# A change to a kernel

A Trainium2 kernel in raw Bass. Each change is traced through the code before it is run; then its result is given, and at the end why.

## The inputs

From the reference program:

~~~python
D_MODEL = 1024
BATCH = 1
SEQ = 256
DEPTH = 2
GRID_W = 64
D_GROUP = 256
N_GROUPS = 4
D_MIX = N_GROUPS * D_GROUP
HEAD_DIM = 64
CONV_A_WIDTH = 31
CONV_B_WIDTH = 3
SWA_Q_HEADS = D_GROUP // HEAD_DIM
SWA_KV_HEADS = 2
SWA_WINDOW = 128
SWA_BLOCK = 128
NA_HEADS = D_GROUP // HEAD_DIM
NA_KH_MAX = 8
NA_KW = 16
ROPE_THETA = 10000.0
EPS = 1e-6
NEG_INF = -1e30
SPLIT_SIZES = (
    D_GROUP, D_GROUP, D_GROUP,
    D_GROUP, D_GROUP, D_GROUP, D_GROUP,
    SWA_Q_HEADS * HEAD_DIM, SWA_KV_HEADS * HEAD_DIM,
    SWA_KV_HEADS * HEAD_DIM, D_GROUP,
    NA_HEADS * HEAD_DIM, NA_HEADS * HEAD_DIM,
    NA_HEADS * HEAD_DIM, D_GROUP,
)
D_IN = sum(SPLIT_SIZES)
D_MIX_2 = D_MODEL
FOX_WIDTH = D_MIX_2 // 4
DIL_WIDTH = D_MIX_2 // 4
HGRN_WIDTH = D_MIX_2 // 2
FOX_HEADS = FOX_WIDTH // HEAD_DIM
DIL_HEADS = DIL_WIDTH // HEAD_DIM
HGRN_EXPAND = 128
HGRN_HEADS = HGRN_WIDTH // HGRN_EXPAND
HGRN_VDIM = HGRN_WIDTH // HGRN_HEADS
HGRN_FDIM = HGRN_HEADS * HGRN_EXPAND
def setup_inputs(seed=0):
    out = dict(first_inputs(seed))
    for name, value in second_inputs(seed + 1).items():
        if name != "x":
            out[name + "_2"] = value
    return out
def setup_inputs(seed=0):
    import zlib
    import numpy as np
    out = dict(_drawn_inputs(seed))
    spreads = {}
    factors = {'conv_a_b': 4.641,
     'ln_a_g': 3.039,
     'ln_a_b': 8.0,
     'swa_sink': 8.0,
     'na_rpb': 5.955,
     'ffn1_norm_2': 4.644,
     'mix_norm_2': 4.104,
     'hgrn_lower_bounds_2': 31.968,
     'hgrn_out_norm_2': 22.678,
     'ffn2_norm_2': 5.581,
     'final_norm_2': 8.283}
    for name, (base, spread) in spreads.items():
        noise = np.random.default_rng([zlib.crc32(name.encode()), seed]).standard_normal(out[name].shape)
        drawn = base * np.exp(spread * noise) if base else spread * noise
        out[name] = jnp.asarray(drawn.astype(out[name].dtype))
    for name, factor in factors.items():
        out[name] = (out[name] * factor).astype(out[name].dtype)
    return out
~~~

## The kernel

This version passes the check below. Parts that the changes do not touch are left out, as marked.

~~~python
from contextlib import ExitStack
import numpy as np
import concourse.bass as bass
from concourse import mybir
F32 = mybir.dt.float32
F32R = mybir.dt.float32r
I32 = mybir.dt.int32
U8 = mybir.dt.uint8
ACT = mybir.ActivationFunctionType
ALU = mybir.AluOpType
X = mybir.AxisListType.X
P = 128
D = 1024
S = 256
KT = D // P
NT = S // P
DEPTH = 2
G = 256
HD = 64
NH = 4
TAPS_A = 31
TAPS_B = 3
PAD_A = TAPS_A // 2
GRID_W = 64
GRID_ROWS = S // GRID_W
RPB_ROWS = 15
RPB_COLS = 31
NA_KW = 16
F = 2816
FT = F // P
RING = 3
EPS = 1e-6
NEG = -1e30
SCALE = HD ** -0.5
LB_FLOOR = 1e-30
LN_SPLIT = 2.0 ** -60
LN_HALF = float(np.log(0.5))
COLS_1 = {n: i * G for i, n in enumerate(
    ["a_u", "a_v", "a_z", "b_b", "b_c", "b_x", "b_z", "c_q", "c_kv", "c_z", "d_q", "d_k", "d_v", "d_z"])}
ORDER_1 = ["a_u", "a_v", "c_q", "c_kv", "d_q", "d_k", "d_v", "c_z", "d_z", "b_c", "b_x", "b_b", "b_z", "a_z"]
WOUT_1 = [2, 3, 1, 0]
FF_COL = 3 * G
COLS_2 = {"fq": 0, "fk": G, "fv": 2 * G, "dq": 3 * G + 4, "dk": 4 * G + 4, "dv": 5 * G + 4}
for _i, _n in enumerate(["hq0", "hq1", "hf0", "hf1", "hi0", "hi1", "hg0", "hg1"]):
    COLS_2[_n] = 6 * G + 4 + _i * G
ORDER_2 = ["hf0", "hf1", "hq0", "hq1", "fq", "fk", "dq", "dk", "fv", "dv", "hi0", "hi1", "hg0", "hg1"]
WOUT_2 = [0, 1, 2, 3]
NPROJ = 14
NWOUT = 4
LAYER_1 = NPROJ + NWOUT
FFN = FT + FT // 2
LAYER_2 = 2 * FFN + NPROJ + NWOUT
BASE_2 = DEPTH * LAYER_1
SLOTS = BASE_2 + DEPTH * LAYER_2
FFN_TURNS = (FT // 2 - 1) // 2
DVE_TAPS_AT = {2: 3, 3: 3, 4: 2, 5: 2, 6: 3, 8: 2, 9: 2, 10: 2, 11: 1}
DVE_TAPS = sum(DVE_TAPS_AT.values())
PROD_RING = 5
CHUNKS = [4, 4, 4, 5, 5, 5, 5, 5, 4]
POOL_TAPS = [(1, j) for j in range(TAPS_A)] + [(0, j) for j in range(DVE_TAPS, TAPS_A)]
TAP_PRODS = len(POOL_TAPS) - 1
PRODS = TAP_PRODS + 4
assert sum(CHUNKS) == TAP_PRODS
GATES_1 = 5
GATES_2 = 4
SC_1, SC_2 = 7, 7
LV_2 = 5
HORDER = [0, 2, 1, 3]
AUX_1 = 9
AUX_ORDER_2 = (["gate", "diag0", "diag1"]
               + [f"{kind}{i}" for i in range(6, 13) for kind in ("level", "turn", "out")
                  if kind == "level" or (kind == "turn" and i in (7, 8)) or (kind == "out" and i >= 9)]
               + ["flip", "cross", "ho0", "ho1", "hn0", "hn1"])
AUX_2 = len(AUX_ORDER_2)
AUX_IX_2 = {n: i for i, n in enumerate(AUX_ORDER_2)}
NORMS = DEPTH + 3 * DEPTH
GAINS = NORMS + 2
PROJ_2 = 2 * FT + NPROJ
PJ_OF = [l * NPROJ for l in range(DEPTH)]
for _l in range(DEPTH):
    PJ_OF += [DEPTH * NPROJ + _l * PROJ_2 + _q for _q in (0, FT, FT + NPROJ)]
LAST_ORDER = [0, 2, 1, 3]
A_CW, A_CB, A_LG, A_LB, A_BW, A_ROWS = 0, 62, 64, 66, 68, 74
B_HN, B_LB, B_ROWS = 0, 4, 8
B_A, B_L1M, B_C1, B_KS, B_ALL = 8, 12, 16, 20, 24
C_ID, C_ROT1, C_SWAP, C_ROT2, C_COS, C_SIN, C_SWA, C_FOX, C_DIL, C_FREQ, C_FXB, NCONST = (
    0, 128, 256, 384, 512, 768, 1024, 1536, 2048, 2560, 2562, 2574)
FXR = 16
FX_TMP, FX_HI, FX_SIGN, FX_ONE, FX_SCALE, FX_BIAS = 0, 1, 2, 3, 4, 8
LEVELS = 7
DIAGONAL, UPPER, MASKS = LEVELS, LEVELS + 1, LEVELS + 2
LEVEL_AT = [2 * KT, 2 * KT - 1, 2 * KT - 2, 2 * KT - 3, 2 * KT - 4, 2 * KT - 5, 2 * KT - 6]
FLIP_AT, CROSS_AT = 3, 10
def constants():
    c = np.zeros((P, NCONST + P), np.float32)
    c[np.arange(P), NCONST + P - 1 - np.arange(P)] = 1.0
    c[:, C_ID:C_ID + P] = np.eye(P)
    for i in range(P):
        d = i % HD
        if d < HD // 2:
            c[i + HD // 2, C_ROT1 + i] = -1.0
        else:
            c[i - HD // 2, C_ROT1 + i] = 1.0
        c[(i + HD) % P, C_SWAP + i] = 1.0
        if d < 8:
            c[i + 8, C_ROT2 + i] = -1.0
        elif d < 16:
            c[i - 8, C_ROT2 + i] = 1.0
    inv = (np.float32(10000.0) ** (-np.arange(0, HD, 2, dtype=np.float32) / np.float32(HD))).astype(np.float32)
    ang = (np.arange(S, dtype=np.float32)[None, :] * inv[np.arange(P) % (HD // 2)][:, None]).astype(np.float32)
    c[:, C_COS:C_COS + S] = np.cos(ang)
    c[:, C_SIN:C_SIN + S] = np.sin(ang)
    f2 = (np.float32(500000.0) ** (-np.arange(0, 16, 2, dtype=np.float32) / np.float32(16))).astype(np.float32)
    d = np.arange(P) % HD
    c[:, C_FREQ] = np.where(d < 16, f2[d % 8], 0.0)
    q = np.arange(S)[:, None]
    k = np.arange(S)[None, :]
    swa = np.where(np.abs(k - q) <= 128, 0.0, NEG)
    causal = np.where(k <= q, 0.0, NEG)
    rel = q - k
    times = ((rel >= 0) & (rel <= 128)).astype(int) + ((rel >= 0) & (rel % 4 == 0)) + ((rel >= 0) & (rel % 16 == 0))
    dil = np.where(times > 0, np.log(np.maximum(times, 1)), NEG)
    for at, m in ((C_SWA, swa), (C_FOX, causal), (C_DIL, dil)):
        c[:, at:at + NT * S] = m.reshape(NT, P, S).transpose(1, 0, 2).reshape(P, NT * S)
    for part in range(4):
        for h in range(NH):
            r = c[part * NH + h]
            r[C_FXB + FX_TMP] = 8.0 if part % 2 else 0.0
            r[C_FXB + FX_HI] = -1.0 if part % 2 else 1.0
            r[C_FXB + FX_SIGN] = -1.0 if part < 2 else 0.0
            r[C_FXB + FX_ONE] = 0.0 if part < 2 else 1.0
            r[C_FXB + FX_SCALE + h] = 0.0 if part < 2 else 1.0
            r[C_FXB + FX_BIAS + h] = 1.0 if part < 2 else 0.0
    m = np.zeros((P, MASKS, P), np.uint8)
    s = np.arange(P)[:, None]
    t = np.arange(P)[None, :]
    for lv in range(LEVELS):
        h = 1 << lv
        m[:, lv] = (s // (2 * h) == t // (2 * h)) & (s // h % 2 != t // h % 2)
    m[:, DIAGONAL] = s == t
    m[:, UPPER] = s < t
    return c, m
def stacks_kernel(nc, a, out):
    with ExitStack() as ctx:
        def sb(name, shape, dt=F32):
            return ctx.enter_context(nc.sbuf_tensor(name, shape, dt))
        def psum(name, shape):
            return ctx.enter_context(nc.psum_tensor(name, shape, F32))
        def sem(name):
            return ctx.enter_context(nc.semaphore(name))
        w_raw = sb("w_raw", [P, RING, 2048])
        w_hi = sb("w_hi", [P, RING, 2048], F32R)
        w_lo = sb("w_lo", [P, RING, 2048], F32R)
        x = sb("x", [P, NT, D])
        h_both = sb("h_both", [P, KT, 2, S], F32R)
        h_hi, h_lo = h_both[:, :, 0, :], h_both[:, :, 1, :]
        y_hi = sb("y_hi", [P, KT, S], F32R)
        y_lo = sb("y_lo", [P, KT, S], F32R)
        proj = sb("proj", [P, NPROJ, 2 * S])
        probs = sb("probs", [P, 2, NH * S])
        xn = probs[:].rearrange("p t d -> p (t d)").rearrange("p (t d) -> p t d", t=NT)
        pT = sb("pT", [P, 2 * NH * P])
        inv_rows = sb("inv_rows", [P, 2, 2 * P])
        tmp = sb("tmp", [P, 2 * S])
        y_f = sb("y_f", [P, 2 * S])
        tanh = sb("tanh", [P, 2 * S])
        kc = sb("kc", [P, 2, S])
        work = sb("work", [P, 4, D])
        at_in = sb("at_in", [P, 2, NH, P])
        at_x = sb("at_x", [P, NH, P])
        cst = sb("cst", [P, NCONST])
        masks = sb("masks", [P, MASKS, P], U8)
        cos2 = sb("cos2", [P, S])
        sin2 = sb("sin2", [P, S])
        gain = pT
        rows = sb("rows", [P, 4, P])
        gT = sb("gT", [P, GAINS * KT])
        row_scale = sb("row_scale", [P, S])
        parA_all = sb("parA_all", [P, DEPTH, A_ROWS])
        parB_all = sb("parB_all", [P, DEPTH, B_ALL])
        sink_all = sb("sink_all", [P, DEPTH * NH])
        sink_of = sb("sink_of", [P, DEPTH, NH])
        foxb_all = sb("foxb_all", [FXR, DEPTH])
        wff_all = sb("wff_all", [P, DEPTH, KT * NH])
        wff_hi, wff_lo = y_lo[:, 5, 0:KT * FXR], y_lo[:, 6, 0:KT * FXR]
        small = sb("small", [P, 64])
        ss, ms, rstd, rstd_2 = small[:, 0:2], small[:, 2:4], small[:, 4:6], small[:, 6:8]
        neg_max, row_sum, row_inv = small[:, 8:16], small[:, 16:24], small[:, 24:32]
        sink_e = small[:, 32:36]
        ss_2, ms_2 = small[:, 60:62], small[:, 62:64]
        hss, hms, hrs = small[:, 36:44], small[:, 44:52], small[:, 52:60]
        minus_half = sb("minus_half", [P, 8])
        fz = sb("fz", [P, PROD_RING, S])
        fox_l, fox_r = y_hi[0:FXR, 4:8, :], y_lo[0:FXR, 4, :]
        ffz, ffs = kc[0:FXR, 0, :], kc[0:FXR, 1, :]
        ffm = at_x[0:FXR, 0:2, :].rearrange("p a b -> p (a b)")
        bound = probs[:, 0, :]
        fxb = cst[0:FXR, C_FXB:C_FXB + 12]
        bn_raw = sb("bn_raw", [P, NT, 6])
        bn = sb("bn", [P, NT, 2])
        ln_rstd = sb("ln_rstd", [P, NT])
        wk = work[:].rearrange("p a b -> p (a b)")
        na_bias = wk[:, 0:2048].rearrange("p (t h k) -> p t h k", t=NT, h=NH)
        WA = S + 2 * PAD_A
        conv_in = wk[:, 2048:2048 + 2 * WA].rearrange("p (c w) -> p c w", c=2)
        o1 = 2048 + 2 * WA
        conv_acc = wk[:, o1:o1 + 2 * S].rearrange("p (c w) -> p c w", c=2)
        o2 = o1 + 2 * S
        WB = S + 2
        cb_in = wk[:, o2:o2 + 2 * WB].rearrange("p (c w) -> p c w", c=2)
        x_gain = wk[:, 2048:4096].rearrange("p (t d) -> p t d", t=NT)
        tmp_act = [wk[:, q * 2 * S:(q + 1) * 2 * S] for q in range(2)]
        tmp_cross = [wk[:, 1024 + q * 2 * S:1024 + (q + 1) * 2 * S] for q in range(2)]
        fwd, rev, xq, ex = work[:, 0, :], work[:, 1, :], work[:, 2, :], work[:, 3, :]
        ident = cst[:, C_ID:C_ID + P]
        rot1 = cst[:, C_ROT1:C_ROT1 + P]
        swap = cst[:, C_SWAP:C_SWAP + P]
        rot2 = cst[:, C_ROT2:C_ROT2 + P]
        padded = y_f[0:DEPTH * NH * RPB_ROWS, 0:2 * P].rearrange("n (a c) -> n a c", a=2)
        flip = rows[:, 3, :]
        pos_i = rows[:, 0:2, :].rearrange("p a b -> p (a b)").bitcast(I32)
        ROWS, TABLES, CONSTS = 16 * 2, 16 * 2, 16 * 6
        wide = psum("wide", [P, 4, 512])
        pj, mix, aux = wide[:, 0:2, :], wide[:, 2, :], wide[:, 3, :]
        big = psum("big", [P, 4, 512])
        scratch = nc.dram_tensor("rpb_rows", (DEPTH * NH * RPB_ROWS, 2, P), F32)
        shifted = nc.dram_tensor("rpb_shifted", (DEPTH * NH * RPB_ROWS, GRID_W, GRID_W), F32).ap()
        raw_in = [sem(f"raw_in{r}") for r in range(RING)]
        hi_ready = sem("hi_ready")
        lo_ready = sem("lo_ready")
        slot_done = sem("slot_done")
        pj_read = [sem("pj_read_even"), sem("pj_read_odd")]
        x_in = [sem("x_in_left"), sem("x_in_right")]
        ident_in, gain_rows_in = sem("ident_in"), sem("gain_rows_in")
        rows_in, table_in, const_in = sem("rows_in"), sem("table_in"), sem("const_in")
        w_half = [sem(f"w_half_{i}{half}") for i in range(2) for half in "ab"]
        first_hi, first_lo = sem("first_hi"), sem("first_lo")
        gains_T, sink_ready = sem("gains_T"), sem("sink_ready")
        rpb_a, rpb_b, rpb_s = sem("rpb_a"), sem("rpb_b"), sem("rpb_s")
        gain_in = sem("gain_in")
        bias_in = sem("bias_in")
        par_T = sem("par_T")
        par_ready = sem("par_ready")
        dve_chain = sem("dve_chain")
        act_chain = sem("act_chain")
        pool_chain = sem("pool_chain")
        setup_act, setup_dve = sem("setup_act"), sem("setup_dve")
        angles_ready, sines_ready = sem("angles_ready"), sem("sines_ready")
        x_block = sem("x_block")
        x_gained = sem("x_gained")
        gT_ready = sem("gT_ready")
        rb_written, rb_ready = sem("rb_written"), sem("rb_ready")
        cross_ready, scaled_ready = sem("cross_ready"), sem("scaled_ready")
        silu_ready = sem("silu_ready")
        ss_ready = sem("ss_ready")
        rstd_ready = sem("rstd_ready")
        xT_ready = sem("xT_ready")
        hhi_ready = sem("hhi_ready")
        h_ready = sem("h_ready")
        acc_done = sem("acc_done")
        sc_written, sc_read = sem("sc_written"), sem("sc_read")
        probs_max, probs_exp = sem("probs_max"), sem("probs_exp")
        pt_written, pt_read = sem("pt_written"), sem("pt_read")
        mix_written, mix_read = sem("mix_written"), sem("mix_read")
        aux_written, aux_read = sem("aux_written"), sem("aux_read")
        yc_ready, yd_ready, yb_ready, ya_ready = sem("yc_ready"), sem("yd_ready"), sem("yb_ready"), sem("ya_ready")
        tanh_ready = sem("tanh_ready")
        gate_done = sem("gate_done")
# ... lines 269 to 294 left out
        def causal_keys(u):
            return P if u % 2 == 0 else S
        def gain_row(n):
            return n if n < DEPTH else n + 1
        def rms_count(n):
            return n if n < DEPTH else n + 1
        def gain_of(n, kt):
            at = gain_row(n) * KT + kt
            return gT[:, at:at + 1]
        def x_turned(kt):
            return big[:, kt // 2, (kt % 2) * S:(kt % 2 + 1) * S]
        def evacuated(q):
            return pj_read[q % 2], q // 2 + 1
        def rows_of(w, l):
            return w.rearrange("l (k p) c -> p l k c", p=P)[:, l]
# ... lines 310 to 312 left out
            def load(base, i, first, second):
                r = i % RING
                sp.wait_ge(lo_ready, base + i + 1)
                sp.sem_inc(sp_step, 1)
                for dst, src in (first, second):
                    sp.dma_start(dst, src).then_inc(raw_in[r], 16)
# ... lines 319 to 328 left out
            def relative_bias(l, s_):
                for r in range(GRID_ROWS):
                    src = shifted.rearrange("n c k -> c n k")[
                        :, bass.ds(l * (NH * RPB_ROWS) + (HORDER[s_] * RPB_ROWS + 7 - r), GRID_ROWS), :]
                    dst = na_bias[(r % 2) * GRID_W:(r % 2 + 1) * GRID_W, r // 2, s_, :]
                    sp.dma_start(dst.rearrange("p (a b) -> p a b", b=GRID_W), src).then_inc(bias_in, 16)
# ... lines 335 to 350 left out
                def gate_up(b, i, col):
                    dst = w_raw[:, i % RING, :].rearrange("p (k c) -> p k c", k=KT)
                    load(b, i, (dst[:, :, 0:P], rows_of(wg, l)[:, :, bass.ds(col, P)]),
                         (dst[:, :, P:G], rows_of(wu, l)[:, :, bass.ds(col, P)]))
                def down(b, i, tile):
                    dst = w_raw[:, i % RING, :].rearrange("p (k c) -> p k c", k=2)
                    src = wd.rearrange("l (k p) c -> p l k c", p=P)[:, l]
                    load(b, i, (dst[:, 0:1], src[:, bass.ds(tile, 1)]), (dst[:, 1:2], src[:, bass.ds(tile + 1, 1)]))
# ... lines 359 to 384 left out
        def _(act):
            links = [0]
            def link(ins):
                links[0] += 1
                ins.then_inc(act_chain, 1)
                act.wait_ge(act_chain, links[0])
            def relink():
                act.sem_clear(act_chain)
                links[0] = 0
            def round_hi(base, base3, i):
                r = i % RING
                act.wait_ge(raw_in[r], (base3 + i // RING) * 32 + 32)
                act.wait_ge(slot_done, base + i + 1)
                nc.scalar.activation(w_hi[:, r, :], w_raw[:, r, :], ACT.Copy).then_inc(hi_ready, 1)
            def square(t):
                nc.scalar.activation(xn[:, t, :], x[:, t, :], ACT.Square,
                                     accum_out=ss[:, t:t + 1]).then_inc(ss_ready, 1)
            def square_gained(t):
                act.wait_ge(ss_ready, (DEPTH + 1) * 2)
                act.wait_ge(x_gained, t + 1)
                nc.scalar.activation(xn[:, t, :], x_gain[:, t, :], ACT.Square,
                                     accum_out=ss_2[:, t:t + 1]).then_inc(ss_ready, 1)
            def normed_x(t):
                act.wait_ge(rstd_ready, DEPTH * 2 + t + 1)
                nc.scalar.activation(x[:, t, :], x_gain[:, t, :], ACT.Copy, scale=rstd[:, t:t + 1])
# ... lines 410 to 422 left out
            def spread_rows(n):
                act.wait_ge(rb_written, n + 1)
                nc.scalar.activation(row_scale[:], big[:, 0, 0:S], ACT.Copy).then_inc(rb_ready, 1)
            def copy_out(base, i, p, q):
                act.wait_ge(slot_done, base + i + 4)
                for t in range(NT):
                    ins = nc.scalar.activation(proj[:, p, t * S:(t + 1) * S], pj[:, p % 2, t * S:(t + 1) * S], ACT.Copy,
                                               scale=rstd[:, t:t + 1])
                ins.then_inc(evacuated(q)[0], 1)
            def gate_tanh(p, g):
                act.wait_ge(gate_done, g + 1)
                nc.scalar.activation(tanh[:], proj[:, p, :], ACT.Tanh, scale=0.5).then_inc(tanh_ready, 1)
# ... lines 435 to 444 left out
            def tap_products(l, k0, k1):
                act.wait_ge(conv_src, l + 1)
                for k in range(k0, k1):
                    c, j = POOL_TAPS[k + 1]
                    into_ring(l * PRODS + k, conv_in[:, c, j:j + S], parA_all[:, l, A_CW + 2 * j + c:A_CW + 2 * j + c + 1])
            def into_ring(n, src, w):
                if n >= PROD_RING:
                    act.wait_ge(prod_used, n - PROD_RING + 1)
                nc.scalar.activation(fz[:, n % PROD_RING, :], src, ACT.Copy, scale=w).then_inc(prod_full, 1)
            def inverse_copy(u, written):
                act.wait_ge(aux_written, written)
                nc.scalar.activation(inv_rows[:, u % 2, :], aux[:, 0:2 * P], ACT.Copy).then_inc(aux_read, 1)
            def second_key(l):
                act.wait_ge(aux_written, l * AUX_1 + 3)
                nc.scalar.activation(kc[:, 1, :], aux[:, 0:S], ACT.Copy).then_inc(aux_read, 1)
# ... lines 460 to 473 left out
            def load_gain(k):
                act.dma_start(gain[:], a["gains"][k].partition_broadcast(P)).then_inc(gain_in, 16)
            def load_tables():
                act.dma_start(cst[:, C_SWA:NCONST], a["consts"][:, C_SWA:NCONST]).then_inc(const_in, 16)
# ... lines 478 to 483 left out
            def half_hi(i, half):
                c = slice(half * 1024, (half + 1) * 1024)
                act.wait_ge(w_half[2 * i + half], 16)
                nc.scalar.activation(w_hi[:, i, c], w_raw[:, i, c], ACT.Copy).then_inc(hi_ready if half else first_hi, 1)
# ... lines 488 to 510 left out
            def bounds_exp():
                act.wait_ge(setup_dve, 1)
                nc.scalar.activation(hss.rearrange("p (l c) -> p l c", l=2), parB_all[:, :, B_LB:B_LB + 4],
                                     ACT.Exp).then_inc(setup_act, 1)
# ... lines 515 to 566 left out
                def cross_copy(b, i, parity):
                    act.wait_ge(slot_done, b + i + 4)
                    nc.scalar.activation(tmp_cross[parity].rearrange("p (c s) -> p c s", s=S),
                                         wide[:, 2 * parity:2 * parity + 2, S:2 * S], ACT.Copy).then_inc(cross_ready, 1)
                def gate_silu(fb_, g, parity):
                    act.wait_ge(scaled_ready, fb_ + g + 1)
                    gate = tmp_act[parity][:, 0:S]
                    nc.scalar.activation(gate, gate, ACT.Silu).then_inc(silu_ready, 1)
# ... lines 575 to 592 left out
            for l in range(DEPTH):
# ... lines 594 to 608 left out
                def magnitude(q):
                    act.wait_ge(*evacuated(mq + q))
                    link(nc.scalar.activation(xq[:, q * 2 * S:(q + 1) * 2 * S], proj[:, q, :], ACT.Abs))
# ... lines 612 to 634 left out
                def query_tanh():
                    act.wait_ge(gate_done, l * GATES_2 + DEPTH * GATES_1 + 1)
                    for q, buf in ((2, tanh), (3, y_f)):
                        act.wait_ge(*evacuated(mq + q))
                        nc.scalar.activation(buf[:], proj[:, q, :], ACT.Tanh, scale=0.5).then_inc(tanh_ready, 1)
                def bound_log():
                    nc.scalar.activation(bound, bound, ACT.Ln, bias=1.0).then_inc(soft_ready, 1)
                def fox_hi():
                    act.wait_ge(ffc_ready, l + 1)
                    nc.scalar.activation(fox_r, ffz, ACT.Copy, scale=1.0 / SCALE).then_inc(fxhi_ready, 1)
# ... lines 645 to 669 left out
                for i, name in enumerate(ORDER_2):
# ... lines 671 to 700 left out
                    if SC_2 + 1 <= i < SC_2 + 5:
                        pt_copy(un, i - SC_2 - 1, l * 4 + 8 + i - SC_2 - 1, causal_keys(i - SC_2 - 1))
                    if LV_2 <= i <= LV_2 - 1 + LEVELS:
                        level_exp(i - LV_2 + 1)
                    if SC_2 <= i < SC_2 + 4:
# ... lines 706 to 722 left out
        def _(dve):
            links = [0]
            def link(ins):
                links[0] += 1
                ins.then_inc(dve_chain, 1)
                dve.wait_ge(dve_chain, links[0])
            def relink():
                dve.sem_clear(dve_chain)
                links[0] = 0
            v = nc.vector
            def split_lo(base, i):
                r = i % RING
                dve.wait_ge(hi_ready, base + i + 1)
                v.tensor_tensor(w_lo[:, r, :], w_raw[:, r, :], w_hi[:, r, :].bitcast(F32),
                                ALU.subtract).then_inc(lo_ready, 1)
# ... lines 738 to 756 left out
            def add_to_x(section, b, sem_, count, factor):
                dve.wait_ge(sem_, count)
                xs = x[:, b % 2, (b // 2) * 512:(b // 2 + 1) * 512]
                v.scalar_tensor_tensor(out=xs, in0=big[:, b, :], scalar=factor, in1=xs,
                                       op0=ALU.mult, op1=ALU.add).then_inc(x_block, 1)
            def gained(t):
                v.tensor_tensor(x_gain[:, t, :], x[:, t, :], gain[:], ALU.mult).then_inc(x_gained, 1)
# ... lines 764 to 780 left out
            def copy_out(base, i, name, q):
                dve.wait_ge(slot_done, base + i + 4)
                if name == "c_kv":
                    v.tensor_tensor(proj[:, i, 0:S], pj[:, i % 2, 0:S], row_scale[:], ALU.mult)
                    for t in range(NT):
                        c = slice(S + t * P, S + (t + 1) * P)
                        ins = v.tensor_scalar(proj[:, i, c], pj[:, i % 2, c], rstd[:, t:t + 1], None, ALU.mult)
                else:
                    view = "p (c s) -> p c s"
                    ins = v.tensor_tensor(proj[:, i, :].rearrange(view, s=S), pj[:, i % 2, :].rearrange(view, s=S),
                                          row_scale[:].unsqueeze(1).to_broadcast([P, 2, S]), ALU.mult)
                ins.then_inc(evacuated(q)[0], 1)
# ... lines 793 to 845 left out
            def half_lo(i, half):
                c = slice(half * 1024, (half + 1) * 1024)
                dve.wait_ge(hi_ready if half else first_hi, i + 1)
                v.tensor_tensor(w_lo[:, i, c], w_raw[:, i, c], w_hi[:, i, c].bitcast(F32),
                                ALU.subtract).then_inc(lo_ready if half else first_lo, 1)
# ... lines 851 to 866 left out
            def bounds_shift():
                link(v.tensor_tensor(t0, raw[0], raw[1], ALU.max))
                v.tensor_tensor(raw[0], raw[0], t0, ALU.subtract)
                v.tensor_tensor(raw[1], raw[1], t0, ALU.subtract).then_inc(setup_dve, 1)
# ... lines 871 to 898 left out
            for l in range(DEPTH):
                base, un, ax = l * LAYER_1, l * 4, [0]
                AX = lambda: l * AUX_1 + ax[0]
                def step_aux():
                    n = AX()
                    ax[0] += 1
                    return n
# ... lines 906 to 1021 left out
                link(v.scalar_tensor_tensor(out=y_f[:], in0=ca, scalar=0.25, in1=proj[:, ix["a_z"], :],
                                            op0=ALU.mult, op1=ALU.mult))
                split_y(y_f[:].rearrange(two, s=S), 0, slice(0, S), ya_ready, l + 1)
                assert ax[0] == AUX_1
                split_lo(base, NPROJ + 1 + RING)
                section_end(l, base, LAYER_1, 1.0, 1)
            def ffn(n, base, pb, last, between=None):
                def evacuate(pb_, g, turn, parity):
                    view = "p (c s) -> p c s"
                    both = tmp_act[parity].rearrange(view, s=S)
                    dve.wait_ge(cross_ready, pb_ + g + 1)
                    v.tensor_tensor(both, wide[:, 2 * parity:2 * parity + 2, 0:S],
                                    tmp_cross[parity].rearrange(view, s=S), ALU.add).then_inc(pj_read[parity], 1)
                    dve.wait_ge(pj_read[parity], PJ_OF[n] // 2 + turn + g // 2 + 1)
                    v.tensor_tensor(both, both, row_scale[:].unsqueeze(1).to_broadcast([P, 2, S]), ALU.mult
                                    ).then_inc(scaled_ready, 1)
                def activation(pb_, g, parity):
                    dve.wait_ge(silu_ready, pb_ + g + 1)
                    yv = y_f[:, parity * S:(parity + 1) * S]
                    link(v.tensor_tensor(yv, tmp_act[parity][:, 0:S], tmp_act[parity][:, S:2 * S], ALU.mult))
                    hi, lo = y_hi[:, g % 4, :], y_lo[:, g % 4, :]
                    link(v.tensor_copy(hi, yv))
                    v.tensor_tensor(lo, yv, hi.bitcast(F32), ALU.subtract).then_inc(prod_ready, 1)
                dve.wait_ge(rb_ready, n + 1)
                for i in range(2):
                    evacuate(pb, i, 0, i)
                    split_lo(base, i + RING)
                    activation(pb, i, i)
                if between:
                    between()
                def turn(j, slots, product_first=()):
                    for i in range(2, 8):
                        s = (i - 2) // 3
                        gg = (i - 2) % 3
                        g = 2 + 2 * s + gg
                        if gg < 2:
                            evacuate(pb + 4 * j, g, 2 * j, g % 2)
                        if i in product_first:
                            activation(pb + 4 * j, g, g % 2)
                        if i in slots:
                            split_lo(base + 6 * j, i + RING)
                        if gg < 2 and i not in product_first:
                            activation(pb + 4 * j, g, g % 2)
                with dve.Fori(0, FFN_TURNS - 1) as j:
                    relink()
                    turn(j, range(2, 8))
                relink()
                turn(FFN_TURNS - 1, range(2, 7), (6,))
                if not last:
                    section_end(n, base, FFN, 0.5, 1)
            for l in range(DEPTH):
                base = l * LAYER_2 + BASE_2
                pj2, fb = l * PROJ_2 + DEPTH * NPROJ, l * (2 * FT)
                mq = pj2 + FT
                ffn(l * 3 + DEPTH, base, fb, False, None if l else bounds_clip)
                mb, un, ax2 = base + FFN, l * 4 + 2 * 4, l * AUX_2 + DEPTH * AUX_1
                parB = parB_all[:, l, :]
                four = lambda w: w.rearrange("p (k g h) -> p k g h", g=4, h=NH)
                wff = wff_all[:, l, :].rearrange("p (k h) -> p k h", h=NH).unsqueeze(2).to_broadcast([P, KT, 4, NH])
                link(v.tensor_copy(four(wff_hi), wff))
                v.tensor_tensor(four(wff_lo), wff, four(wff_hi.bitcast(F32)), ALU.subtract).then_inc(par_ready, 1)
                ix = {n: i for i, n in enumerate(ORDER_2)}
                def aux_in(what):
                    dve.wait_ge(aux_written, ax2 + AUX_IX_2[what] + 1)
                    dve.sem_inc(dve_step, 1)
                def aux_freed(what):
                    dve.wait_ge(aux_read, ax2 + AUX_IX_2[what] + 2)
                def plain_y(i, kt):
                    u = i - SC_2 - 2
                    aux_freed(f"out{i}")
                    cols = slice((u % 2) * P, (u % 2 + 1) * P)
                    two = "p (c s) -> p c s"
                    yv = y_f[:, 0:2 * P].rearrange(two, s=P)
                    dve.wait_ge(mix_written, un + u + 2)
                    v.tensor_tensor(yv, mix[:, 0:2 * P].rearrange(two, s=P), inv_rows[:, u % 2, :].rearrange(two, s=P),
                                    ALU.mult).then_inc(mix_read, 1)
                    dve.wait_ge(mix_read, un + u + 2)
                    split_y(yv, kt, cols, yc_ready if u < 2 else yd_ready, l * 2 + 2 * DEPTH + u % 2 + 1)
                keys_of, queries_of = xq[:, 0:NH * P], xq[:, NH * P:2 * NH * P]
                def factors(lv):
                    hn = 1 << lv
                    dve.wait_ge(exp_ready, l * 8 + lv + 1)
                    if lv == LEVELS:
                        tile = lambda b, t: b.rearrange("p (h t s) -> p h t s", t=NT, s=P)[:, :, t]
                        packed = lambda b: b.rearrange("p (h s) -> p h s", s=P)
                        v.tensor_tensor(packed(keys_of), tile(kk, 0), tile(ex, 0), ALU.mult)
                        v.tensor_tensor(packed(queries_of), tile(qq, 1), tile(ex, 1), ALU.mult).then_inc(xq_ready, 1)
                        return
                    side = lambda b, t, s_: b.rearrange("p (h t n s x) -> p h t n s x", t=NT, s=2, x=hn,
                                                        n=P // (2 * hn))[:, :, t, :, s_]
                    def packed(b, t, s_):
                        heads = b.rearrange("p (h q) -> p h q", q=P)
                        return (heads[:, :, ::-1] if t else heads).rearrange("p h (n s x) -> p h n s x", s=2, x=hn)[:, :, :, s_]
                    for t in range(NT):
                        v.tensor_tensor(packed(keys_of, t, 0), side(kk, t, 0), side(ex, t, 0), ALU.mult)
                        ins = v.tensor_tensor(packed(queries_of, t, 1), side(qq, t, 1), side(ex, t, 1), ALU.mult)
                    ins.then_inc(xq_ready, 1)
                spread_mask = lambda m: masks[:, m, :].unsqueeze(1).to_broadcast([P, NH, P])
                by_head = aux.rearrange("p (h t) -> p h t", h=NH)
                def take_diagonal(what, tile):
                    aux_in(what)
                    v.copy_predicated(at_in[:, tile], spread_mask(DIAGONAL), by_head).then_inc(aux_read, 1)
                def take_level(what, lv):
                    aux_in(what)
                    v.copy_predicated(at_x[:], spread_mask(lv), by_head).then_inc(aux_read, 1)
                def take_sums():
                    v.copy_predicated(at_in[:, 0], spread_mask(UPPER), at_x[:])
                    aux_in("flip")
                    v.copy_predicated(at_in[:, 1], spread_mask(UPPER), by_head[:, :, ::-1]).then_inc(aux_read, 1)
                    aux_in("cross")
                    v.tensor_copy(at_x[:].rearrange("p h t -> p (h t)"), aux).then_inc(aux_read, 1)
                def head(b, h):
                    return b[:, h * S:(h + 1) * S]
                kk = proj[:, 0:2, :].rearrange("p a b -> p (a b)")
                qq = proj[:, 2:4, :].rearrange("p a b -> p (a b)")
                g0 = l * GATES_2 + DEPTH * GATES_1
                def output_gate(g, i):
                    dve.wait_ge(tanh_ready, g0 + g + 1)
                    for h in range(2):
                        nw = B_HN + 2 * (g - 2) + h
                        ins = v.tensor_scalar(proj[:, i, h * S:(h + 1) * S], tanh[:, h * S:(h + 1) * S], 1.0,
                                              parB[:, nw:nw + 1], ALU.add, ALU.mult)
                    ins.then_inc(gate_done, 1)
                def first_four():
                    copy_out(mb, 0, "hf0", mq)
                    if l == 0:
                        bounds_logs()
                    split_lo(mb, RING)
                    copy_out(mb, 1, "hf1", mq + 1)
                    aux_in("gate")
                    v.tensor_tensor(ffz, aux[0:FXR, 0:S], row_scale[0:FXR, :], ALU.mult).then_inc(aux_read, 1)
                    aux_freed("gate")
                    dve.sem_inc(ff_ready, 1)
                    copy_out(mb, 2, "hq0", mq + 2)
                    dve.wait_ge(soft_ready, l * 2 + 1)
                    v.scalar_tensor_tensor(out=fwd, in0=kk, scalar=0.0, in1=xq, op0=ALU.min,
                                           op1=ALU.subtract).then_inc(soft_used, 1)
                    split_lo(mb, 1 + RING)
                    v.scalar_tensor_tensor(out=ex, in0=kk, scalar=0.0, in1=xq, op0=ALU.max,
                                           op1=ALU.add).then_inc(soft_used, 1)
                    dve.wait_ge(fflog_ready, l + 1)
                    v.tensor_tensor_scan(ffz, ffs, ffm, 0.0, ALU.mult, ALU.add).then_inc(ffc_ready, 1)
                    dve.wait_ge(fwd_read, l + 1)
                    for h in range(NH):
                        ins = v.tensor_scalar(head(fwd, h), head(fwd, h), parB[:, B_L1M + h:B_L1M + h + 1],
                                              parB[:, B_A + h:B_A + h + 1], ALU.add, ALU.max)
                    link(ins)
                    split_lo(mb, 2 + RING)
                    copy_out(mb, 3, "hq1", mq + 3)
                    for g, (q, buf) in enumerate(((2, tanh), (3, y_f))):
                        dve.wait_ge(tanh_ready, g0 + g + 1)
                        v.scalar_tensor_tensor(out=proj[:, q, :], in0=buf[:], scalar=1.0, in1=proj[:, q, :],
                                               op0=ALU.add, op1=ALU.mult).then_inc(gate_done, 1)
                    copy_out(mb, 4, "fq", mq + 4)
                    dve.wait_ge(soft_ready, l * 2 + 2)
                    link(v.tensor_tensor(fwd, fwd, bound, ALU.add))
                    dve.wait_ge(rev_ready, l + 1)
                    dve.sem_inc(fr_ready, 1)
                def first_level():
                    take_diagonal("diag0", 0)
                    split_lo(mb, 3 + RING)
                    dve.wait_ge(fxhi_ready, l + 1)
                    dve.wait_ge(ffm_ready, l + 1)
                    v.scalar_tensor_tensor(out=fox_r, in0=fox_r.bitcast(F32), scalar=fxb[:, FX_HI:FX_HI + 1], in1=ffm,
                                           op0=ALU.mult, op1=ALU.add).then_inc(fxv_ready, 1)
                    copy_out(mb, 5, "fk", mq + 5)
                    take_diagonal("diag1", 1)
                    dve.wait_ge(gate_done, g0 + 3)
                    factors(0)
                    split_lo(mb, 4 + RING)
                dve.wait_ge(rb_ready, l * 3 + 3 + 1)
                first_four()
                first_level()
                for i, name in list(enumerate(ORDER_2))[LV_2 + 1:]:
                    pl = i - LV_2 - 1
                    split_lo(mb, i - 1 + RING)
                    if pl < LEVELS:
                        take_level(f"level{i}", pl)
                        factors(pl + 1)
                    else:
                        take_sums()
                    if name not in ("fv", "dv", "hi0", "hi1"):
                        copy_out(mb, i, name, mq + i)
                    u = i - SC_2
                    if 0 <= u - 1 < 4:
                        finish(un, u - 1, False)
                    if 0 <= u < 4:
                        at = (C_FOX if u < 2 else C_DIL) + (u % 2) * S
                        n = causal_keys(u)
                        soft(un, u, cst[:, at:at + n].unsqueeze(1).to_broadcast([P, NH, n]), None, n)
                    if i in (7, 8):
                        dve.wait_ge(sines_ready, l + 1)
                        q = proj[:, ix["dq" if i == 7 else "dk"], :]
                        rotate(ax2 + AUX_IX_2[f"turn{i}"], q, cos2[:], sin2[:], 2, q)
                    if 0 <= u - 2 < 4:
                        plain_y(i, 0 if u - 2 < 2 else 2)
                    if name == "hg0":
                        output_gate(2, i)
                def head_sums(t):
                    dve.wait_ge(ho_copied, l * NT + t + 1)
                    v.tensor_reduce(hss[:, 4 * t:4 * t + 4], rev[:, t * 2 * S:(t + 1) * 2 * S].rearrange("p (h e) -> p h e", h=NH),
                                    X, ALU.add).then_inc(ho_ready, 1)
                def head_norm(t):
                    dve.wait_ge(hms_ready, DEPTH + l * NT + t + 1)
                    o = fwd[:, t * 2 * S:(t + 1) * 2 * S].rearrange("p (h e) -> p h e", h=NH)
                    v.tensor_tensor(o, o, hrs[:, 4 * t:4 * t + 4].unsqueeze(2).to_broadcast([P, NH, P]),
                                    ALU.mult).then_inc(hon_ready, 1)
                def head_gate(t):
                    aux_in(f"hn{t}")
                    cols = slice(t * P, (t + 1) * P)
                    gate = proj[:, ix["hg0"]:ix["hg0"] + 2, :].rearrange("p a (b s) -> p (a b) s", s=S)[:, :, cols]
                    yv = y_f[:].rearrange("p (h s) -> p h s", s=P)
                    v.tensor_tensor(yv, aux.rearrange("p (h s) -> p h s", s=P), gate, ALU.mult).then_inc(aux_read, 1)
                    aux_freed(f"hn{t}")
                    hi, lo = y_hi[:, 4:8, cols], y_lo[:, 4:8, cols]
                    link(v.tensor_copy(hi, yv))
                    v.tensor_tensor(lo, yv, hi.bitcast(F32), ALU.subtract).then_inc(yh_ready, 1)
                    dve.wait_ge(yh_ready, l * NT + t + 1)
                head_sums(0)
                output_gate(3, NPROJ - 1)
                head_norm(0)
                split_lo(mb, NPROJ - 1 + RING)
                head_sums(1)
                head_norm(1)
                head_gate(0)
                head_gate(1)
                split_lo(mb, NPROJ + RING)
                split_lo(mb, NPROJ + 1 + RING)
                section_end(l * 3 + DEPTH + 1, mb, LAYER_1, 1.0, 1)
                ffn(l * 3 + DEPTH + 2, mb + LAYER_1, fb + FT, l == DEPTH - 1)
            for pos, b in enumerate(LAST_ORDER):
                sem_, count = (acc_done, (NORMS - 1) * 3 + pos + 1) if pos < 3 else (slot_done, SLOTS + 3)
                add_to_x(NORMS - 1, b, sem_, count, 0.5)
            dve.wait_ge(gain_in, 32)
            for t in range(NT):
                scaled(GAINS - 1, t).then_inc(out_ready, 1)
        @block.gpsimd
        def _(pool):
            g = nc.gpsimd
            links = [0]
            def link(ins):
                links[0] += 1
                ins.then_inc(pool_chain, 1)
                pool.wait_ge(pool_chain, links[0])
            def relink():
                pool.sem_clear(pool_chain)
                links[0] = 0
            def inverse_root(out_, sums, scratch_, count, n, ready):
                link(g.tensor_scalar(scratch_, sums, 1.0 / count, EPS, ALU.mult, ALU.add))
                g.tensor_tensor(out_, scratch_, minus_half[:, 0:n], ALU.pow).then_inc(ready, 1)
            def norm(k):
                for t in range(NT):
                    c = slice(t, t + 1)
                    pool.wait_ge(ss_ready, k * 2 + t + 1)
                    pool.sem_inc(pool_step, 1)
                    inverse_root(rstd[:, c], ss[:, c], ms[:, c], D, 1, rstd_ready)
            link(g.memset(minus_half[:], -0.5))
            link(g.tensor_scalar(ms, minus_half[:, 0:NT], -2.0, 0.0, ALU.mult, ALU.add))
            link(g.tensor_tensor(rstd, ms, minus_half[:, 0:NT], ALU.pow))
            half = NA_KW // 2
            table = a["na_rpb"].rearrange("l h r c -> (l h r) c")
            link(g.memset(padded, NEG))
            pool.dma_start(padded[:, 0, 63 - half:63 + half], table[:, RPB_COLS // 2 - half:RPB_COLS // 2 + half]).then_inc(rpb_a, 16)
            pool.dma_start(padded[:, 1, 48:48 + RPB_COLS], table).then_inc(rpb_a, 16)
            pool.wait_ge(rpb_a, 32)
            pool.dma_start(scratch.ap(), padded).then_inc(rpb_b, 16)
            pool.wait_ge(rpb_b, 16)
            def spread_table(l):
                right, last = GRID_W - half + 1, GRID_W - NA_KW
                n, at = NH * RPB_ROWS, l * NH * RPB_ROWS * 2 * P
                band = lambda first, step, rows_, cols: bass.AP(scratch, at + first, [[2 * P, n], [step, rows_], [1, cols]])
                dst = shifted[l * n:(l + 1) * n]
                for to, src in (
                        (dst[:, half:right, :], band(63 - half, -1, right - half, GRID_W)),
                        (dst[:, 0:half, 0:NA_KW], band(P + 63, -1, half, NA_KW)),
                        (dst[:, 0:half, NA_KW:], band(0, 0, half, last)),
                        (dst[:, right:, last:], band(P + 63 - right + last, -1, half - 1, NA_KW)),
                        (dst[:, right:, 0:last], band(0, 0, half - 1, last))):
                    pool.dma_start(to, src).then_inc(rpb_s, 16)
            norm(0)
            spread_table(0)
            g.memset(at_in[:], 0.0)
            link(g.memset(at_x[:], 0.0))
            for l in range(DEPTH):
                def add_product(n, acc):
                    pool.wait_ge(prod_full, n + 1)
                    g.tensor_tensor(acc, acc, fz[:, n % PROD_RING, :], ALU.add).then_inc(prod_used, 1)
                    pool.wait_ge(prod_used, n + 1)
                part = inv_rows[:, 0, :]
                link(g.memset(part, 0.0))
                pool.wait_ge(conv_src, l + 1)
                pool.sem_inc(pool_step, 1)
                for k, (c, j) in enumerate(POOL_TAPS):
                    if k == 0:
                        link(g.tensor_scalar(conv_acc[:, c], conv_in[:, c, j:j + S], parA_all[:, l, A_CW + 2 * j + c:A_CW + 2 * j + c + 1],
                                             parA_all[:, l, A_CB + c:A_CB + c + 1], ALU.mult, ALU.add))
                        continue
                    add_product(l * PRODS + k - 1, conv_acc[:, c] if c else part)
                pool.wait_ge(conv_part, l + 1)
                pool.sem_inc(pool_step, 1)
                g.tensor_tensor(conv_acc[:, 0], conv_acc[:, 0], part, ALU.add).then_inc(conv_ready, 1)
                if l < DEPTH - 1:
                    spread_table(l + 1)
                two = "p (c s) -> p c s"
                b_c, b_x, b_b = (proj[:, ORDER_1.index(n), :] for n in ("b_c", "b_x", "b_b"))
                cbx = b_c.rearrange(two, s=S)
                for n in ("b_c", "b_x"):
                    pool.wait_ge(*evacuated(l * NPROJ + ORDER_1.index(n)))
                pool.sem_inc(pool_step, 1)
                g.tensor_tensor(cb_in[:, :, 1:1 + S], cbx, b_x.rearrange(two, s=S), ALU.mult).then_inc(short_in, 1)
                for c in range(2):
                    pool.wait_ge(short_first, l * 2 + c + 1)
                    for j in range(1, TAPS_B):
                        add_product(l * PRODS + TAP_PRODS + 2 * c + j - 1, cbx[:, c])
                pool.wait_ge(*evacuated(l * NPROJ + ORDER_1.index("b_b")))
                pool.sem_inc(pool_step, 1)
                g.tensor_tensor(b_c, b_c, b_b, ALU.mult).then_inc(short_conv, 1)
                pool.wait_ge(ho_ready, l + 1)
                pool.sem_inc(pool_step, 1)
                inverse_root(ln_rstd[:], ln_rstd[:], ms, 1.0, NT, hms_ready)
                norm(l + 1)
            link(g.tensor_scalar(ms_2, ms, EPS, None, ALU.mult))
            for t in range(NT):
                c = slice(t, t + 1)
                pool.wait_ge(ss_ready, (DEPTH + 1) * 2 + t + 1)
                pool.sem_inc(pool_step, 1)
                link(g.tensor_scalar(ms_2[:, c], ss_2[:, c], 1.0 / D, ms_2[:, c], ALU.mult, ALU.add))
                g.tensor_tensor(rstd_2[:, c], ms_2[:, c], minus_half[:, 0:1], ALU.pow).then_inc(rstd_ready, 1)
            for l in range(DEPTH):
                if l:
                    norm(l * 3 + 3)
                turns = at_x[:, 0:2, :].rearrange("p a b -> p (a b)")
                angle, part_of = kc[:, 0, :], kc[:, 1, :]
                link(g.tensor_copy(angle, pos_i))
                link(g.tensor_scalar(angle, angle, cst[:, C_FREQ:C_FREQ + 1], None, ALU.mult))
                for dst, quarter in ((sin2[:], 0.0), (cos2[:], 0.25)):
                    link(g.tensor_scalar(turns, angle, 1.0 / (2 * np.pi), quarter, ALU.mult, ALU.add))
                    link(g.tensor_scalar(turns, turns, 12582912.0, None, ALU.add))
                    link(g.tensor_scalar(turns, turns, -12582912.0, None, ALU.add))
                    link(g.tensor_copy(dst, angle))
                    for part in (-6.28125, -0.0019350051879882812, -3.0199159819e-07):
                        link(g.tensor_scalar(part_of, turns, part, None, ALU.mult))
                        link(g.tensor_tensor(dst, dst, part_of, ALU.add))
                    link(g.tensor_scalar(dst, dst, 2 * np.pi * quarter, None, ALU.add))
                    link(g.tensor_scalar(dst, dst, 3.1415925, -3.1415925, ALU.min, ALU.max))
                pool.sem_inc(angles_ready, 1)
                norm(l * 3 + 4)
                g.memset(rev, 0.0).then_inc(rev_ready, 1)
                pool.wait_ge(ff_ready, l + 1)
                link(g.tensor_scalar(ffm, ffz, foxb_all[:, l:l + 1], 0.0, ALU.add, ALU.min))
                pool.wait_ge(ffl_ready, l + 1)
                link(g.tensor_tensor(ffm, ffm, ffs, ALU.subtract))
                g.memset(ffs, 1.0).then_inc(fflog_ready, 1)
                pool.wait_ge(ffc_ready, l + 1)
                pool.sem_inc(pool_step, 1)
                g.tensor_scalar(ffm, ffz, fxb[:, FX_TMP:FX_TMP + 1], None, ALU.mult).then_inc(ffm_ready, 1)
                for lv in range(LEVELS):
                    hn = 1 << lv
                    f = fwd.rearrange("p (n s h) -> p n s h", s=2, h=hn)
# ... lines 1381 to 1394 left out
        def _(pe):
            t_ = nc.tensor
            def product(o, a_hi, a_lo, b_hi, b_lo, first, last):
                t_.matmul(o, a_hi, b_hi, start=first, stop=False, skip_group_check=True)
                t_.matmul(o, a_hi, b_lo, start=False, stop=False, skip_group_check=True)
                return t_.matmul(o, a_lo, b_hi, start=False, stop=last, skip_group_check=True)
            def slot(i, k):
                r = i % RING
                return (w_hi[:, r, :].rearrange("p (k c) -> p k c", k=k),
                        w_lo[:, r, :].rearrange("p (k c) -> p k c", k=k))
# ... lines 1405 to 1464 left out
            def turn_parameters():
                pe.wait_ge(rows_in, ROWS)
                for r, n in enumerate((A_ROWS, A_ROWS, DEPTH * B_ROWS)):
                    ins = t_.transpose(mix[:, r * P:r * P + n], rows[0:n, r, :], ident[0:n, 0:n])
                ins.then_inc(par_T, 1)
# ... lines 1470 to 1514 left out
                def out_of(s_):
                    return big[:, s_ // 2, (s_ % 2) * S:(s_ % 2) * S + keys]
# ... lines 1517 to 1563 left out
                def aux_free():
                    pe.wait_ge(aux_read, l * AUX_1 + n_aux[0] + 1)
                    n_aux[0] += 1
# ... lines 1567 to 1569 left out
                    def second_key():
                        aux_free()
                        pe.wait_ge(qk_ready, l * 2 + 2)
                        t_.matmul(aux[:, 0:S], swap, kc[:, 0, :], start=True, stop=True).then_inc(aux_written, 1)
# ... lines 1574 to 1592 left out
                        def half(b, h):
                            return b[(h % 2) * HD:(h % 2 + 1) * HD]
# ... lines 1595 to 1633 left out
                def free(g, turn):
                    return pj_read[g % 2], q // 2 + g // 2 + turn
                def down(b, i, pbj, d, first, last):
                    pe.wait_ge(prod_ready, pbj + 2 * d + 4)
                    pe.wait_ge(lo_ready, b + i + 4)
                    tm_sum(b, i, first, last, (2 * d) % 4)
# ... lines 1640 to 1660 left out
            for l in range(DEPTH):
# ... lines 1662 to 1668 left out
                def aux_free(what):
                    assert AUX_IX_2[what] == n_aux2[0]
                    pe.wait_ge(aux_read, ax0 + n_aux2[0] + 1)
                    n_aux2[0] += 1
# ... lines 1673 to 1684 left out
                for i, name in enumerate(ORDER_2):
                    pl = i - LV_2 - 1
                    def first_diagonal():
                        pe.wait_ge(kk_ready, l + 1)
                        pe.wait_ge(gate_done, l * GATES_2 + DEPTH * GATES_1 + 3)
                        level_tile("diag0", kk, qq, 0, 0)
                    def level():
                        pe.wait_ge(xq_ready, l * 8 + pl + 2)
                        packed_tile(f"level{i}")
                    def turn_second():
                        aux_free("flip")
                        pe.wait_ge(const_in, CONSTS)
                        t_.matmul(aux, flip, at_x[:].rearrange("p h t -> p (h t)"), start=True, stop=True).then_inc(aux_written, 1)
                    def cross():
                        pe.wait_ge(xq_ready, l * 8 + LEVELS + 2)
                        packed_tile("cross")
                    if pl == -1:
                        between = {KT: first_diagonal}
                    elif 0 <= pl < LEVELS:
                        between = {LEVEL_AT[pl]: level}
                    else:
                        between = {FLIP_AT: turn_second, CROSS_AT: cross} if pl == LEVELS else {}
                    if i >= 2:
                        project(mb, i, evacuated(mq + i - 2), i % 2, "TM" if name in ("fv", "dv", "hi0", "hi1") else "FM", between)
                    if pl == -1:
                        level_tile("diag1", kk, qq, 1, 1)
                    if 2 * KT in between:
# ... lines 1712 to 1725 left out
                    def half(name_, h):
                        return proj[(h % 2) * HD:(h % 2 + 1) * HD, ix[name_], (h // 2) * S:(h // 2 + 1) * S]
# ... lines 1728 to 1782 left out
_INS = ["x", "w_in", "w_out", "swa_sink", "na_rpb", "positions_2", "ffn1_w_gate_2", "ffn1_w_up_2", "ffn1_w_down_2",
        "w_in_2", "fox_forget_bias_2", "w_out_2", "ffn2_w_gate_2", "ffn2_w_up_2", "ffn2_w_down_2"]
def kernel(**inputs):
# ... lines 1786 to 1790 left out
    given["fox_forget_bias_2"] = np.ascontiguousarray(np.tile(np.asarray(inputs["fox_forget_bias_2"]), (1, 4)).T)
# ... lines 1792 to 1804 left out
    for name, arr in given.items():
        arrays[f"in_{name}"] = arr
        handles[name] = nc.dram_tensor(f"in_{name}", arr.shape, mybir.dt.from_np(arr.dtype), kind="ExternalInput").ap()
    out = nc.dram_tensor("out", (1, S, D), F32, kind="ExternalOutput").ap()
# ... lines 1809 to 1812 left out
~~~

## The check

Each version is built for the chip and then run in the instruction-level simulator with its race detector on. The run must end, and the outputs must be finite and agree with the reference within bounds. A version can fail by a data race, a semaphore race, a deadlock, NaN or inf, wrong values, a read of memory that it has not written, or a refusal by the build. The simulator fills memory that was never written with NaN and refuses most reads of bytes that still belong to an earlier tile.

## Change 1, to the kernel above

~~~diff
--- before.py
+++ after.py
@@ -90,7 +90,7 @@
 LEVELS = 7
 DIAGONAL, UPPER, MASKS = LEVELS, LEVELS + 1, LEVELS + 2
 LEVEL_AT = [2 * KT, 2 * KT - 1, 2 * KT - 2, 2 * KT - 3, 2 * KT - 4, 2 * KT - 5, 2 * KT - 6]
-FLIP_AT, CROSS_AT = 3, 10
+FLIP_AT, CROSS_AT = 5, 10
 def constants():
     c = np.zeros((P, NCONST + P), np.float32)
     c[np.arange(P), NCONST + P - 1 - np.arange(P)] = 1.0
@@ -1198,8 +1198,6 @@
                     if pl < LEVELS:
                         take_level(f"level{i}", pl)
                         factors(pl + 1)
-                    else:
-                        take_sums()
                     if name not in ("fv", "dv", "hi0", "hi1"):
                         copy_out(mb, i, name, mq + i)
                     u = i - SC_2
~~~

### Trace

1. The diff, hunk by hunk.
   - Hunk 1 sets `FLIP_AT` from 3 to 5; `CROSS_AT` stays 10. It is a key of the `between` dict that PE passes to `project` for `pl == LEVELS`, moving the point where `turn_second` is issued.
   - Hunk 2 removes `else: take_sums()` from the DVE loop over `ORDER_2`. It touches `at_in`, `at_x`, `aux` (PSUM bank 3 of `wide`), `aux_written`, `aux_read`, `dve_step`.

2. When did the removed branch run? `LV_2 = 5`, so the loop takes i = 6..13 and `pl = i - 6` runs 0..7. `pl < LEVELS` (7) holds for i = 6..12; the `else` ran once per layer, at i = 13 (`hg1`). The definition of `take_sums` remains, but the printed lines show no other call.

3. What did the removed block carry?
   - `v.copy_predicated(at_in[:, 0], spread_mask(UPPER), at_x[:])`.
   - `aux_in("flip")`: a wait on `aux_written` and `dve_step` plus 1, then a copy into `at_in[:, 1]` with `aux_read` plus 1.
   - `aux_in("cross")`: the same wait and step, then `tensor_copy` into `at_x` with `aux_read` plus 1.
   
   So two `aux_read` increments per layer and two `dve_step` increments vanish.

4. Does hunk 1 alone do harm? For i = 13, PE's `between = {FLIP_AT: turn_second, CROSS_AT: cross}`. Keys 5 and 10 stay distinct and in order, and `LEVEL_AT` shows keys up to 2·KT = 16 in use, so 5 should be a valid position. `AUX_ORDER_2` wants flip before cross, and 5 < 10 keeps that. The body of `project` is left out. Hunk 1 gives no fault of its own in the printed lines.

5. Who waits on the lost `aux_read`? PE's `aux_free(what)` asserts order and does `pe.wait_ge(aux_read, ax0 + n_aux2[0] + 1)`, one more count per aux use. Index the list: gate 0, diag0 1, diag1 2. Then i = 6: level 3; i = 7: level 4, turn 5; i = 8: level 6, turn 7; i = 9..12: level and out, 8 to 15; i = 13: level13 does not appear since range(6, 13) ends at 12. That gives flip 16, cross 17, ho0 18, ho1 19, hn0 20, hn1 21; `AUX_2` = 22.

6. Question: can flip still be written? It waits for `aux_read` at ax0 + 17, meaning that entries 0..15 are read and one offset count exists. The offset matches `aux_freed`, which waits index + 2 for that entry's own read. Entries 0..15 are still read by code the diff leaves alone, so `turn_second` runs and raises `aux_written`.

7. Question: can cross be written? Its body is `packed_tile`, left out, but it is given the name "cross", and each entry of `AUX_ORDER_2` is consumed by an `aux_free` asserting `AUX_IX_2[what] == n_aux2[0]`. Its wait would be `aux_read >= ax0 + 18`, which needs flip's read. That increment came only from the removed line. No later read can supply it: ho0 and following come after cross on PE's queue and need yet higher counts.

8. Could another engine supply the missing counts? ACT raises `aux_read` in `inverse_copy` and `second_key`, for entries of their own. `head_gate` raises it on DVE only after `aux_in("hn0")`, which waits on `aux_written` at ax2 + 21. PE cannot write that while it stands at cross. A loop closes: PE needs `aux_read`, and DVE's next raise needs PE's `aux_written`.

9. Even if `packed_tile` held no such wait, ho0 or hn0 would be short by two, and `aux_freed("hn0")` on DVE would wait for ax2 + 22 with a total of two fewer. For layer 0, ax2 = DEPTH·AUX_1 = 18: the wait is for 40, and after hn0's own read the count stands at 38 unless hn1 is read, which `head_gate(1)` does after it on the same queue. DVE would hang there independently of the left-out body.

10. Does anything fail before the hang? Without the copies, `at_in` lacks its upper part, giving wrong values, but they reach the output only if the run ends. Question: does a race arise first? `at_x` was last written by `take_level("level12", 6)`, whose `aux_read` precedes flip's count, so `turn_second`'s read of `at_x` is ordered. Cross would overwrite `aux` unread, but it is held. Two fewer `dve_step` increments would leave any waiter there short; no such waiter is printed, and a shortage stalls rather than races.

11. Does the build object first? `take_sums` uncalled is legal Python, and the asserted order of names is on PE and unchanged. No new operand appears.

12. Weighing: the missing `aux_read` increments are met on every schedule in layer 0 of the second stack, stalling PE at cross, with DVE stalled behind it. Wrong sums would come only later. The forecast is a deadlock.

Verdict before the run: it deadlocks (chance of passing: 2 in 100).

### Result

The version deadlocked.

~~~text
DeadlockException: Deadlock detected!
simulate(): machine quiescent with 50 timeline(s) still parked — deadlock:
  core 0 I-1651: parked on SemWait { wait: SyncWait { sync_type: semaphore, id: 159, ant_name: Some("aux_written"), wait_mode: sem_ge_imm, wait_value: Some(37), wait_reg: None }, receive_overhead_ns: 8 }
  core 0 I-3441: parked on SemWait { wait: SyncWait { sync_type: semaphore, id: 105, ant_name: Some("slot_done"), wait_mode: sem_ge_imm, wait_value: Some(86), wait_reg: None }, receive_overhead_ns: 7 }
  core 0 I-411: parked on SemWait { wait: SyncWait { sync_type: semaphore, id: 104, ant_name: Some("lo_ready"), wait_mode: sem_ge_imm, wait_value: Some(89), wait_reg: None }, receive_overhead_ns: 0 }
[cut]
~~~

## Why change 1 failed

Another version passed the same check. Against the failing version:

~~~diff
--- before.py
+++ after.py
@@ -1194,6 +1194,8 @@
                 first_level()
                 for i, name in list(enumerate(ORDER_2))[LV_2 + 1:]:
                     pl = i - LV_2 - 1
+                    if pl == LEVELS:
+                        take_sums()
                     split_lo(mb, i - 1 + RING)
                     if pl < LEVELS:
                         take_level(f"level{i}", pl)
~~~

With `take_sums()` gone, nothing reads "flip" and "cross" out of `aux`, so two `aux_read` increments per layer vanish.

In layer 0 of the second stack, `ax2` is 18; flip is entry 16 and cross entry 17. PE's `aux_free` counts one per entry, so cross needs flip's read, which never comes. PE issues `cross` inside `project` of slot 13, and likely parks there with `aux_written` at 18 + 17 = 35.

The message fits. `mb` is 36 + 33 = 69, and `slot_done` 86 = 69 + 13 + 4 is the wait in DVE's `copy_out` for "hg1". `aux_written` 37 = 18 + 18 + 1 is the count for "ho0", likely its left-out reader. The message labels no engine, and what the `lo_ready` wait of 89 stands for is not settled here.

The repair's `if pl == LEVELS:` with `take_sums()` restores both reads, and also the copies into `at_in` and `at_x`: a cure. It runs before `split_lo` and `copy_out`. `FLIP_AT` at 5 remains in the passing version, so it was harmless.

The rule is in the code: `wait_ge` on a count no one raises. The same waits would hang a chip (not run).

The trace in hindsight. Steps 7 and 8 decided it: cross needs flip's `aux_read`, and no printed line left can supply it. The recounts hold: flip 16, cross 17, `ax2` 18, the wait of 40 and the count of 38 in step 9. Step 7 rested on the left-out `packed_tile`, and step 4 on the left-out `project`. The result supports a stop inside slot 13, since DVE's likely stop is `copy_out` for "hg1" at `slot_done` 86, earlier than the `head_gate` wait of step 9. The pass with `FLIP_AT` at 5 settles step 4's doubt. Step 10's wrong values were never reached.

To carry over. When a change removes a consumer block, list every semaphore increment inside it and recount the next producer wait on that count: here one missing read of a shared PSUM buffer stopped PE at its next entry.
